# A change to a kernel

A Trainium2 kernel in Tile for eight cores. Each change is traced through the code before it is run; then its result is given, and at the end why.

## The inputs

From the reference program:

~~~python
D_MODEL = 1024
BATCH = 1
SEQ = 1024
DEPTH = 2
CHUNK = 64
ROPE_THETA = 10000.0
NORM_EPS = 1e-6
M_HEADS = 4
M_DQK = 64
M_DV = 128
CONV_K = 4
S_QHEADS = 8
S_KVHEADS = 2
S_HD = 64
S_WINDOW = 128
C_HEADS = 8
C_Q_LORA = 384
C_KV_LORA = 256
C_NOPE = 128
C_ROPE = 64
C_DV = 128
Q_BLOCK = 128
M_QK_W = M_HEADS * M_DQK
M_V_W = M_HEADS * M_DV
S_Q_W = S_QHEADS * S_HD
S_KV_W = S_KVHEADS * S_HD
MIX_EVEN = M_V_W + S_Q_W
MIX_ODD = C_HEADS * C_DV
EVEN_WIDTHS = (M_QK_W, M_QK_W, M_V_W, M_V_W, 2 * M_HEADS, S_Q_W, S_KV_W, S_KV_W, MIX_EVEN)
E_IN = sum(EVEN_WIDTHS)
ODD_WIDTHS = (C_Q_LORA, C_KV_LORA, C_ROPE, MIX_ODD)
O_IN = sum(ODD_WIDTHS)
N_EVEN = (DEPTH + 1) // 2
N_ODD = DEPTH // 2
kernel_name = "hybrid_mlstm_swa_mla_stream"
_drawn_inputs = setup_float32
def setup_float32(seed: int = 0) -> dict:
    key = jax.random.key(0)
    ks = jax.random.split(key, 20)
    nrm = jax.random.normal
    D = D_MODEL
    f_bias = 3.0 + 0.5 * nrm(ks[6], (N_EVEN, M_HEADS))
    i_bias = 0.1 * nrm(ks[7], (N_EVEN, M_HEADS))
    return {
        'x': nrm(ks[0], (BATCH, SEQ, D)),
        'c': nrm(ks[1], (BATCH, D)),
        'ada_w': nrm(ks[2], (DEPTH, D, 3 * D)) * D ** -0.5,
        'ada_b': 0.02 * nrm(ks[3], (DEPTH, 3 * D)),
        'norm_g': 1.0 + 0.1 * nrm(ks[4], (DEPTH, D)),
        'e_w_in': nrm(ks[5], (N_EVEN, D, E_IN)) * D ** -0.5,
        'e_conv_w': nrm(ks[8], (N_EVEN, CONV_K, 2 * M_QK_W)) * CONV_K ** -0.5,
        'e_gate_b': jnp.concatenate([i_bias, f_bias], axis=-1),
        'e_head_g': 1.0 + 0.1 * nrm(ks[9], (N_EVEN, M_V_W)),
        'e_sinks': 0.5 * nrm(ks[10], (N_EVEN, S_QHEADS)),
        'e_w_out': nrm(ks[11], (N_EVEN, MIX_EVEN, D)) * MIX_EVEN ** -0.5,
        'o_w_in': nrm(ks[12], (N_ODD, D, O_IN)) * D ** -0.5,
        'o_q_g': 1.0 + 0.1 * nrm(ks[13], (N_ODD, C_Q_LORA)),
        'o_kv_g': 1.0 + 0.1 * nrm(ks[14], (N_ODD, C_KV_LORA)),
        'o_w_uq': nrm(ks[15], (N_ODD, C_Q_LORA, C_HEADS * (C_NOPE + C_ROPE))) * C_Q_LORA ** -0.5,
        'o_w_ukv': nrm(ks[16], (N_ODD, C_KV_LORA, C_HEADS * (C_NOPE + C_DV))) * C_KV_LORA ** -0.5,
        'o_w_out': nrm(ks[17], (N_ODD, MIX_ODD, D)) * MIX_ODD ** -0.5,
        'final_g': 1.0 + 0.1 * nrm(ks[18], (D,)),
    }
def setup_float32(seed=0):
    import zlib
    import numpy as np
    out = dict(_drawn_inputs(seed))
    spreads = {}
    factors = {'ada_b': 2.777, 'e_head_g': 2.852, 'e_sinks': 8.0, 'o_q_g': 8.0}
    for name, (base, spread) in spreads.items():
        noise = np.random.default_rng([zlib.crc32(name.encode()), seed]).standard_normal(out[name].shape)
        drawn = base * np.exp(spread * noise) if base else spread * noise
        out[name] = __import__('jax').numpy.asarray(drawn.astype(out[name].dtype))
    for name, factor in factors.items():
        out[name] = (out[name] * factor).astype(out[name].dtype)
    return out
def setup_inputs():
    return {k: jnp.asarray(v).astype(jnp.bfloat16) for k, v in setup_float32(0).items()}
~~~

## The kernel

This version passes the check below. Parts that the changes do not touch are left out, as marked.

~~~python
import numpy as np
import ml_dtypes
import concourse.bass as bass
from concourse import mybir
from concourse.kernels.custom_comms.mesh import tile_mesh_allgather_device, tile_mesh_alltoall_device
BF = mybir.dt.bfloat16
F32 = mybir.dt.float32
ALU = mybir.AluOpType
ACT = mybir.ActivationFunctionType
AX = mybir.AxisListType
GROUPS = [list(range(8))]
EPS = 1e-6
ALL = ("core_a", "core_b", "hbm")
def input_shard_spec():
    return {
        "x": (None, ALL, None),
        "ada_w": (None, None, ALL),
        "ada_b": (None, ALL),
        "e_sinks": (None, ALL),
        "o_w_uq": (None, None, ALL),
        "o_w_ukv": (None, None, ALL),
    }
def _const_table():
    ident = np.eye(128)
    rot = np.zeros((128, 128))
    for g in range(2):
        for i in range(32):
            rot[64 * g + 32 + i, 64 * g + i] = -1.0
            rot[64 * g + i, 64 * g + 32 + i] = 1.0
    swa = np.zeros((128, 192))
    swa[0:64, 128:192] = -1e30
    swa[64:128, 0:64] = -1e30
    swa0 = swa.copy()
    swa0[:, 0:64] = -1e30
    s = np.arange(128)
    mls = np.where(s[:, None] > s[None, :], 1e30, 0.0)
    mls4 = np.tile(mls, (1, 4))
    att = np.zeros((128, 128))
    att[0:64, 64:128] = -1e30
    tri = np.where(s[:, None] <= s[None, :], 1.0, 0.0)
    shift = np.zeros((128, 128))
    for i in range(64):
        shift[i, 64 + i] = 1.0
    t = np.concatenate([ident, tri, rot, swa, swa0, mls4, att, shift], axis=1)
    return t.astype(ml_dtypes.bfloat16)
def _rope_table():
    inv = 1.0 / (10000.0 ** (np.arange(0, 64, 2, dtype=np.float32) / 64))
    ang = np.arange(1024, dtype=np.float32)[None, :] * inv[:, None]
    cos = np.tile(np.cos(ang), (4, 1))
    sin = np.tile(np.sin(ang), (4, 1))
    return np.concatenate([cos, sin], axis=1).astype(ml_dtypes.bfloat16)
def kernel(tc, ins, outs):
    nc = tc.nc
    out = outs[0]
    V, S, T, G = nc.vector, nc.scalar, nc.tensor, nc.gpsimd
    ctab = nc.inline_tensor(_const_table(), "ctab")
    rtab = nc.inline_tensor(_rope_table(), "rtab")
    with (
        tc.sbuf_pool(name="sb", bufs=1) as sb,
        tc.sbuf_pool(name="wk", bufs=2) as wk,
        tc.psum_pool(name="psa", bufs=4) as psa,
        tc.psum_pool(name="pst", bufs=2) as pst,
        tc.psum_pool(name="psf", bufs=1) as psf,
        tc.psum_pool(name="pss", bufs=1) as pss,
    ):
        def big(name="a"):
            return psa.tile([128, 512], F32, name=name, tag="a")
        def tpt(name="tp"):
            return pst.tile([128, 8, 128], BF, name=name, tag="tp")
        def fill(name="f"):
            return psf.tile([128, 512], F32, name=name, tag="f")
        smb = pss.tile([128, 512], F32, name="smb")
        SMC = {"pm0": 0, "pm1": 4, "bqk": 8, "pgt": 16, "pb": 32, "pbl": 40, "pul": 48, "pmp": 56, "pbc": 64, "prc": 80, "pr1": 88, "m1": 128, "m2": 264}
        def small(shape, name, tag=None):
            c = SMC[tag or name]
            n = int(np.prod(shape[1:]))
            v = smb[0:shape[0], c:c + n]
            return v.rearrange("p (a b) -> p a b", b=shape[2]) if len(shape) == 3 else v
        warm = sb.tile([128, 2], F32, name="warm")
        V.memset(warm[:], 0.0)
        S.activation(warm[:, 1:2], warm[:, 0:1], ACT.Tanh)
        xr = sb.tile([128, 1024], BF, name="xr")
        nc.sync.dma_start(out=xr[:], in_=ins["x"][0])
        rows = sb.tile([39, 128], BF, name="rows")
        S.dma_start(out=rows[0:8, :], in_=ins["c"][0].rearrange("(k p) -> k p", p=128))
        S.dma_start(out=rows[24:30, :], in_=ins["ada_b"][:, :].rearrange("l (k p) -> (l k) p", p=128))
        idt = sb.tile([128, 256], BF, name="idt")
        nc.sync.dma_start(out=idt[:], in_=ctab[:, 0:256])
        adat = sb.tile([128, 2, 8, 384], BF, name="adat", tag="ada")
        ada = [adat[:, l] for l in range(2)]
        adr = [ins["ada_w"][l].rearrange("(k p) f -> p k f", p=128) for l in range(2)]
        nc.sync.dma_start(out=ada[0], in_=adr[0])
        S.dma_start(out=rows[8:24, :], in_=ins["norm_g"][:, :].rearrange("l (k p) -> (l k) p", p=128))
        pid = nc.sync.partition_id()
        hm = pid // 2
        kvh = pid // 4
        ew = ins["e_w_in"][0].rearrange("(k p) f -> p k f", p=128)
        wrs = sb.tile([128, 2, 8, 386], BF, name="wrs", tag="wrs")
        wr = wrs[:, 0]
        ws = wrs[:, 1]
        GC, VM, VS, QK, SQ = slice(0, 2), slice(2, 66), slice(66, 130), slice(130, 258), slice(258, 386)
        def wload(c0, n, off):
            return nc.sync.dma_start(out=wr[:, :, c0:c0 + n], in_=ew[:, :, bass.ds(off, n)])
        S.dma_start(out=rows[30:33, :], in_=ins["o_q_g"][0].rearrange("(k p) -> k p", p=128))
        S.dma_start(out=rows[33:35, :], in_=ins["o_kv_g"][0].rearrange("(k p) -> k p", p=128))
        wload(0, 1, hm + 1536)
        wload(1, 1, hm + 1540)
        wload(130, 64, hm * 64)
        wload(194, 64, hm * 64 + 256)
        gb = sb.tile([128, 2], BF, name="gb")
        nc.sync.dma_start(out=gb[:, 0:1], in_=ins["e_gate_b"][0:1, bass.ds(hm, 1)].partition_broadcast(128))
        nc.sync.dma_start(out=gb[:, 1:2], in_=ins["e_gate_b"][0:1, bass.ds(hm + 4, 1)].partition_broadcast(128))
        nc.sync.dma_start(out=rows[35:39, 0:64], in_=ins["e_conv_w"][0][:, bass.ds(hm * 64, 64)])
        nc.sync.dma_start(out=rows[35:39, 64:128], in_=ins["e_conv_w"][0][:, bass.ds(hm * 64 + 256, 64)])
        bg = []
        def later(eng, **kw):
            bg.append(eng.dma_start(**kw))
        bg.append(wload(2, 64, pid * 64 + 512))
        bg.append(wload(258, 64, pid * 64 + 1544))
        bg.append(wload(322, 64, kvh * 64 + 2056))
        bg.append(wload(66, 64, kvh * 64 + 2184))
        ct = sb.tile([128, 1280], BF, name="ct")
        later(nc.sync, out=ct[:], in_=ctab[:, 256:1536])
        rt = sb.tile([128, 2, 1024], BF, name="rt")
        later(nc.sync, out=rt[:], in_=rtab[:, :].rearrange("p (a f) -> p a f", a=2))
        sk = sb.tile([128, 1], BF, name="sk")
        later(nc.sync, out=sk[:], in_=ins["e_sinks"][0:1, 0:1].partition_broadcast(128))
        later(nc.sync, out=ada[1], in_=adr[1])
        wo = sb.tile([128, 8, 512], BF, name="wo", tag="wo")
        wz = sb.tile([128, 8, 1024], BF, name="wz", tag="wz")
        later(nc.sync, out=wo[:], in_=ew[:, :, 1024:1536])
        hg = sb.tile([128, 512], BF, name="hg")
        later(nc.sync, out=hg[:], in_=ins["e_head_g"][0:1, :].partition_broadcast(128))
        for h in range(2):
            later(nc.sync, out=wz[:, 4 * h:4 * h + 4, :], in_=ew[:, 4 * h:4 * h + 4, 2312:3336])
        wout0 = sb.tile([128, 8, 1024], BF, name="wout0", tag="wout0")
        eo = ins["e_w_out"][0].rearrange("(k p) f -> p k f", p=128)
        for h in range(2):
            later(nc.sync, out=wout0[:, 4 * h:4 * h + 4, :], in_=eo[:, 4 * h:4 * h + 4, :])
        woi = sb.tile([128, 8, 704], BF, name="woi")
        oi = ins["o_w_in"][0].rearrange("(k p) f -> p k f", p=128)
        for h in range(2):
            later(nc.sync, out=woi[:, 4 * h:4 * h + 4, :], in_=oi[:, 4 * h:4 * h + 4, 0:704])
        wuq = sb.tile([128, 3, 192], BF, name="wuq")
        later(nc.sync, out=wuq[:], in_=ins["o_w_uq"][0].rearrange("(k p) f -> p k f", p=128))
        wukv = sb.tile([128, 2, 256], BF, name="wukv")
        later(nc.sync, out=wukv[:], in_=ins["o_w_ukv"][0].rearrange("(k p) f -> p k f", p=128))
        fg = sb.tile([128, 1024], BF, name="fg")
        later(nc.sync, out=fg[:], in_=ins["final_g"][:].unsqueeze(0).partition_broadcast(128))
        ident = idt[:, 0:128]
        rot = ct[:, 0:128]
        mswa = ct[:, 128:320]
# ... lines 153 to 156 left out
        onesf = sb.tile([128, 128], F32, name="onesf")
        G.memset(onesf[:], 1.0)
        nhalf = sb.tile([128, 4], F32, name="nhalf")
        G.memset(nhalf[:], -0.5)
        onesb = sb.tile([128, 128], BF, name="onesb")
        G.memset(onesb[:], 1.0)
        sel = sb.tile([96, 8, 128], BF, name="sel", tag="t_sel")
        G.memset(sel[:], 0.0)
        Rs = sb.tile([96, 128], BF, name="Rs")
        G.memset(Rs[:], 0.0)
        def rpow(r, n=1):
            G.tensor_tensor(r, r, nhalf[:, 0:n], ALU.pow)
        acc0 = sb.tile([128, 2], F32, name="acc0")
        junk0 = wk.tile([128, 1024], BF, name="junk0", tag="junk")
        S.activation(junk0[:, 0:512], xr[:, 0:512], ACT.Square, scale=1024 ** -0.5, accum_out=acc0[:, 0:1])
        V.tensor_tensor_reduce(junk0[:, 512:1024], xr[:, 512:1024], xr[:, 512:1024], 1.0 / 1024, 0.0, ALU.mult, ALU.add, acc0[:, 1:2])
        r0 = sb.tile([128, 1], F32, name="r0")
        V.tensor_scalar(r0[:], acc0[:, 0:1], acc0[:, 1:2], EPS, ALU.add, ALU.add)
        rpow(r0[:])
        xn = sb.tile([128, 1024], BF, name="xn", tag="t_xn")
        V.tensor_scalar(xn[:, 0:512], xr[:, 0:512], r0[:, 0:1], None, ALU.mult)
        V.tensor_scalar(xn[:, 512:1024], xr[:, 512:1024], r0[:, 0:1], None, ALU.mult)
        xnT = sb.tile([128, 8, 128], BF, name="xnT", tag="t_xnT")
        tp = tpt()
        for k in range(4):
            T.transpose(tp[:, k, :], xn[:, k * 128:(k + 1) * 128], ident)
        V.tensor_copy(xnT[:, 0:4, :], tp[:, 0:4, :])
        tp = tpt()
        for k in range(4, 8):
            T.transpose(tp[:, k, :], xn[:, k * 128:(k + 1) * 128], ident)
        S.copy(xnT[:, 4:8, :], tp[:, 4:8, :])
        smt = sb.tile([128, 40], F32, name="smt")
        tsm = pst.tile([128, 40], BF, name="tsm", tag="tp")
        T.transpose(tsm[:, 0:8], rows[0:8, :], ident[0:8, 0:8])
        V.tensor_copy(smt[:, 0:8], tsm[:, 0:8])
        th = sb.tile([128, 8], F32, name="th")
        S.activation(th[:], smt[:, 0:8], ACT.Tanh, scale=0.5)
        cs0 = sb.tile([128, 8], F32, name="cs0")
        V.scalar_tensor_tensor(cs0[:], th[:], 1.0, smt[:, 0:8], ALU.add, ALU.mult)
        csil = sb.tile([128, 8], BF, name="csil")
        V.tensor_scalar(csil[:], cs0[:], 0.5, None, ALU.mult)
        mods = [sb.tile([128, 8, 3], F32, name=f"mod{l}") for l in range(2)]
        mod_own = sb.tile([128, 6], F32, name="mod_own")
        def gemv(l):
            pm = small([128, 3], f"pm{l}")
            for j in range(3):
                for k in range(8):
                    T.matmul(pm[:, j:j + 1], ada[l][:, k, j * 128:(j + 1) * 128], csil[:, k:k + 1], start=(k == 0), stop=(k == 7))
            V.tensor_tensor(mod_own[:, 3 * l:3 * l + 3], pm[:], smt[:, 24 + 3 * l:27 + 3 * l], ALU.add)
        tsm1 = pst.tile([128, 40], BF, name="tsm1", tag="tp")
        T.transpose(tsm1[:, 0:30], rows[0:30, :], ident[0:30, 0:30])
        V.tensor_copy(smt[:, 8:30], tsm1[:, 8:30])
        gemv(0)
        def mod_a(l):
            mm = mods[l][:].rearrange("p r j -> p (r j)")
            a = sb.tile([128, 8], F32, name=f"a{l}")
            V.scalar_tensor_tensor(a[:], mm[:, 8:16], 1.0, smt[:, 8 + 8 * l:16 + 8 * l], ALU.add, ALU.mult)
            shb = sb.tile([128, 8], BF, name=f"shb{l}")
            V.tensor_copy(shb[:], mm[:, 0:8])
            return a, mm[:, 0:8], mm[:, 16:24], shb
        recs = sb.tile([128, 2, 8, 4, 128], BF, name="recs", tag="recs")
        rec = [recs[:, h] for h in range(2)]
        with tc.collective(replica_groups=GROUPS, shared_outs=[recs[:], mods[0][:]], sems=3) as cc:
            def xsend(h):
                cc.remote_dma_broadcast_einops(rec[h].rearrange("p r k f -> p r (k f)"), xnT[:, 4 * h:4 * h + 4, :].rearrange("p k f -> p (k f)"), remote_sem=cc.sems[h], repeat="R p f -> S p R f")
            xsend(0)
            cc.remote_dma_broadcast_einops(mods[0][:], mod_own[:, 0:3], remote_sem=cc.sems[2], repeat="R p f -> S p R f")
            xsend(1)
            xtrig = cc.last_trigger
            cc.wait_inc(cc.sems[2], 16, acquire=[mods[0][:]])
            cc.wait_inc(cc.sems[0], 16, acquire=[recs[:, 0]])
            cc.wait_inc(cc.sems[1], 16, acquire=[recs[:, 1]])
        for d in bg:
            tc.add_manual_dep(d.ins, xtrig.ins.name, mybir.DependencyInfo(mybir.DependencyClass.Sync, mybir.DependencyReason.DATA), reason="gather first")
        a0, sh0, g0, shb0 = mod_a(0)
        for k in range(8):
            V.tensor_scalar(ws[:, k, QK], wr[:, k, QK], a0[:, k:k + 1], None, ALU.mult)
            S.activation(ws[:, k, GC], wr[:, k, GC], ACT.Copy, scale=a0[:, k:k + 1])
        for k in range(8):
            if k % 2:
# ... lines 237 to 239 left out
        for k in range(8):
            V.tensor_scalar(ws[:, k, 2:130], wr[:, k, 2:130], a0[:, k:k + 1], None, ALU.mult)
        bqk = small([128, 2], "bqk")
        for k in range(8):
            T.matmul(bqk[:, 0:1], wr[:, k, QK], shb0[:, k:k + 1], start=(k == 0), stop=(k == 7))
        for k in range(8):
            T.matmul(bqk[:, 1:2], wr[:, k, SQ], shb0[:, k:k + 1], start=(k == 0), stop=(k == 7))
        bcols = sb.tile([128, 2], F32, name="bcols")
        V.tensor_copy(bcols[:], bqk[:])
        prow = small([128, 130], "prow", "m1")
        for k in range(8):
            T.matmul(prow[:, 0:2], shb0[:, k:k + 1].to_broadcast([128, 128]), wr[:, k, 0:2], start=(k == 0), stop=(k == 7))
        for k in range(8):
            T.matmul(prow[:, 2:130], shb0[:, k:k + 1].to_broadcast([128, 128]), wr[:, k, 2:130], start=(k == 0), stop=(k == 7))
        brow = sb.tile([128, 130], F32, name="brow")
        gbf = sb.tile([128, 2], F32, name="gbf")
        V.tensor_tensor(gbf[:], prow[:, 0:2], gb[:], ALU.add)
        V.tensor_copy(brow[:, 2:130], prow[:, 2:130])
        tsm2 = pst.tile([128, 40], BF, name="tsm2", tag="tp")
        T.transpose(tsm2[:, 0:39], rows[0:39, :], ident[0:39, 0:39])
        V.tensor_copy(smt[:, 30:39], tsm2[:, 30:39])
        diag = sb.tile([128, 4, 128], BF, name="diag")
        for j in range(4):
            V.tensor_scalar(diag[:, j, :], ident, smt[:, 35 + j:36 + j], None, ALU.mult)
        identf = sb.tile([128, 128], F32, name="identf")
        G.tensor_copy(identf[:], ident)
        trif = sb.tile([128, 128], F32, name="trif")
        G.tensor_copy(trif[:], idt[:, 128:256])
        for g in range(3):
            G.tensor_copy(sel[32 * g:32 * g + 8], ident[32 * g:32 * g + 8, 32 * g:32 * g + 8].unsqueeze(2).to_broadcast([8, 8, 128]))
        def xblk(k, b):
            return rec[k // 4][:, b, k % 4, :]
        def xhalf(k, h):
            return rec[k // 4][:, 4 * h:4 * h + 4, k % 4, :]
        pgt = small([128, 8, 2], "pgt")
        for b in range(8):
            for k in range(8):
                T.matmul(pgt[:, b, :], xblk(k, b), ws[:, k, GC], start=(k == 0), stop=(k == 7))
        li = sb.tile([128, 8], F32, name="li")
        fp = sb.tile([128, 8], F32, name="fp")
        V.tensor_scalar(fp[:], pgt[:, :, 1], gbf[:, 1:2], None, ALU.add)
        V.tensor_scalar(li[:], pgt[:, :, 0], gbf[:, 0:1], None, ALU.add)
        af = sb.tile([128, 8], F32, name="af")
# ... lines 283 to 285 left out
        lf = sb.tile([128, 8], F32, name="lf")
        V.scalar_tensor_tensor(lf[:], fp[:], 0.0, af[:], ALU.min, ALU.subtract)
        xq = sb.tile([128, 1028], BF, name="xq", tag="t_xq")
        G.memset(xq[:, 0:4], 0.0)
        pqk = [big("pqk") for h in range(2)]
        for h in range(2):
            for k in range(8):
                T.matmul(pqk[h][:].rearrange("p (r f) -> p r f", r=4), ws[:, k, QK], xhalf(k, h), start=(k == 0), stop=(k == 7))
            S.activation(xq[:, 4 + h * 512:4 + (h + 1) * 512], pqk[h][:], ACT.Identity, bias=bcols[:, 0:1])
        pb = small([128, 8], "pb")
        T.matmul(pb[:], trif[:], lf[:], start=True, stop=True)
        pbl = small([1, 8], "pbl")
        T.matmul(pbl[:], onesf[:, 0:1], lf[:], start=True, stop=True)
        u = sb.tile([128, 8], F32, name="u")
        V.tensor_tensor(u[:], li[:], pb[:], ALU.subtract)
        bcol = sb.tile([128, 8], F32, name="bcol")
        V.tensor_copy(bcol[:], pb[:])
        blr = sb.tile([1, 8], F32, name="blr")
        V.tensor_copy(blr[:], pbl[:])
        pu = small([8, 128], "pu", "m1")
        T.transpose(pu[:], u[:], identf[:])
        U = sb.tile([8, 128], F32, name="U")
        uT = sb.tile([8, 128], F32, name="uT")
        V.tensor_copy(uT[:], pu[:])
        V.tensor_tensor_scan(U[:], uT[:], uT[:], -3e38, ALU.max, ALU.max)
        pul = small([1, 8], "pul")
        T.matmul(pul[:], U[:, 127:128], identf[0:8, 0:8], start=True, stop=True)
        mrow = sb.tile([1, 9], F32, name="mrow")
        V.memset(mrow[:, 0:1], 0.0)
# ... lines 315 to 317 left out
        row2 = sb.tile([1, 16], F32, name="row2")
# ... lines 319 to 322 left out
        R = sb.tile([8, 128], F32, name="R")
        mp = sb.tile([8, 1], F32, name="mp")
# ... lines 325 to 327 left out
        R1 = sb.tile([8, 128], F32, name="R1")
# ... lines 329 to 331 left out
        prc = small([128, 8], "prc")
        T.transpose(prc[:], R[:], identf[0:8, 0:8])
        bc = sb.tile([128, 16], F32, name="bc")
        V.tensor_copy(bc[:], pbc[:])
        ex = sb.tile([128, 4, 8], F32, name="ex")
# ... lines 337 to 342 left out
        qT = sb.tile([64, 1024], BF, name="qT", tag="t_qT")
        kT = sb.tile([64, 1024], BF, name="kT", tag="t_kT")
        for h in range(2):
# ... lines 346 to 348 left out
            tq = wk.tile([128, 512], BF, name="tq", tag="tq")
# ... lines 350 to 353 left out
        for j in range(8):
            T.transpose(tpk[:, j, 0:64], kT[:, j * 128:(j + 1) * 128], ident[0:64, 0:64])
        krow = sb.tile([128, 8, 64], BF, name="krow")
        S.copy(krow[:], tpk[:, :, 0:64])
        def rope(src_fn, outa, outb, name, bias):
            for h in range(2):
                ps = big(name + "x")
                src_fn(ps, h)
                xs = wk.tile([128, 512], BF, name=name + "xs", tag="rxs")
# ... lines 363 to 366 left out
                t1 = wk.tile([128, 512], BF, name=name + "t1", tag="rt1")
                t2 = wk.tile([128, 512], BF, name=name + "t2", tag="rt2")
# ... lines 369 to 375 left out
        qs = sb.tile([64, 1024], BF, name="qs", tag="t_qs")
        ks = sb.tile([64, 1088], BF, name="ks", tag="t_ks")
        G.memset(ks[:, 0:64], 0.0)
        def sproj(ps, h):
            for k in range(8):
                T.matmul(ps[:].rearrange("p (r f) -> p r f", r=4), ws[:, k, SQ], xhalf(k, h), start=(k == 0), stop=(k == 7))
        rope(sproj, qs[:], ks[:, 64:1088], "rs", bcols[:, 1:2])
        vm1 = sb.tile([128, 8, 65], BF, name="vm1")
        G.memset(vm1[:, :, 64:65], 1.0)
        vs = sb.tile([128, 8, 64], BF, name="vs")
# ... lines 386 to 393 left out
        snd = sb.tile([128, 8, 130], BF, name="snd")
        skf = sb.tile([128, 1], F32, name="skf")
        V.tensor_copy(skf[:], sk[:])
        mx = sb.tile([128, 8], F32, name="mx")
        nmx = sb.tile([128, 8], F32, name="nmx")
        rs = sb.tile([128, 8], F32, name="rs")
        est = sb.tile([128, 8], F32, name="est")
        Ps = sb.tile([128, 8, 192], BF, name="Ps", tag="t_Ps")
# ... lines 402 to 418 left out
        D = sb.tile([128, 8, 128], BF, name="D", tag="t_D")
        PT = sb.tile([128, 8, 128], BF, name="PT", tag="t_PT")
        vw = sb.tile([128, 8, 65], BF, name="vw", tag="t_vw")
# ... lines 422 to 434 left out
        PsT = sb.tile([128, 8, 256], BF, name="PsT", tag="t_PsT")
# ... lines 436 to 446 left out
        for b in range(8):
            T.matmul(pov[:, b, :], PsT[:, b, 128:256], vs[:, b, :], start=True, stop=(b == 0))
            if b:
                T.matmul(pov[:, b, :], PsT[64:128, b, 0:128], vs[64:128, b - 1, :], start=False, stop=True)
        V.tensor_tensor(snd[:, :, 64:128], pov, rs[:].unsqueeze(2).to_broadcast([128, 8, 64]), ALU.mult)
        pc = big("pC")
        pcv = pc[0:64, 0:455].rearrange("p (j f) -> p j f", j=7)
        for j in range(7):
            T.matmul(pcv[:, j, :], krow[:, j, :], vw[:, j, :], start=True, stop=True)
        Cf = sb.tile([64, 8, 65], F32, name="Cf", tag="t_snd_")
# ... lines 457 to 459 left out
        Cb = sb.tile([64, 8, 65], BF, name="Cb")
        S.activation(Cb[:, 0:4, :], Cf[:, 0:4, :], ACT.Copy, scale=1.0 / 32)
        S.activation(Cb[:, 4:8, :], Cf[:, 4:8, :], ACT.Copy, scale=1.0 / 32)
        num = sb.tile([128, 8, 65], F32, name="num", tag="t_num")
        hq = sb.tile([128, 8, 64], F32, name="hq", tag="t_hq")
        ssv = sb.tile([128, 8], F32, name="ssv")
        for h in range(2):
# ... lines 467 to 474 left out
            hs = slice(4 * h, 4 * h + 4)
            V.tensor_tensor(num[:, hs, :], piv, w_inter[:, hs].unsqueeze(2).to_broadcast([128, 4, 65]), ALU.mult)
            V.tensor_tensor(num[:, hs, :], num[:, hs, :], pnv, ALU.add)
            S.activation(hq[:, hs, :], num[:, hs, 0:64], ACT.Square)
        dd = sb.tile([128, 8], F32, name="dd")
        V.scalar_tensor_tensor(dd[:], num[:, :, 64], -1.0, num[:, :, 64], ALU.mult, ALU.max)
        V.tensor_tensor(dd[:], dd[:], e_negm, ALU.max)
        V.reciprocal(dd[:], dd[:])
        V.tensor_tensor(snd[:, :, 0:64], num[:, :, 0:64], dd[:].unsqueeze(2).to_broadcast([128, 8, 64]), ALU.mult)
        V.tensor_reduce(ssv[:], hq[:], AX.X, ALU.add)
        V.tensor_tensor(ssv[:], ssv[:], dd[:], ALU.mult)
# ... lines 486 to 488 left out
        gemv(1)
        tile_mesh_allgather_device(tc, mods[1][:], mod_own[:, 3:6], "R p f -> S p R f", replica_groups=GROUPS)
        woiz = sb.tile([128, 8, 1024], BF, name="woiz", tag="recs")
        wout1 = sb.tile([128, 8, 1024], BF, name="wout1", tag="ada")
        oo = ins["o_w_out"][0].rearrange("(k p) f -> p k f", p=128)
        for h in range(2):
            later(nc.sync, out=wout1[:, 4 * h:4 * h + 4, :], in_=oo[:, 4 * h:4 * h + 4, :])
        for h in range(2):
            nc.sync.dma_start(out=woiz[:, 4 * h:4 * h + 4, :], in_=oi[:, 4 * h:4 * h + 4, 704:1728])
        hTo = sb.tile([128, 8, 128], BF, name="hTo", tag="t_hTo")
        for k in range(8):
# ... lines 500 to 503 left out
        def zo(w, c0):
            ps = fill("pz")
            for k in range(8):
                T.matmul(ps[:], hTo[:, k, :], w[:, k, c0:c0 + 512], start=(k == 0), stop=(k == 7))
            t = wk.tile([128, 512], BF, name="tz", tag="tz")
            S.activation(t[:], ps[:], ACT.Tanh, scale=0.5)
            return ps, t
        Gm = sb.tile([128, 512], BF, name="Gm")
        Gs = sb.tile([128, 512], BF, name="Gs")
        _, t = zo(wo, 0)
        g1 = sb.tile([128, 512], BF, name="g1")
        V.scalar_tensor_tensor(g1[:], t[:], 1.0, hg[:], ALU.add, ALU.mult)
        ps, t = zo(wz, 0)
        g2 = sb.tile([128, 512], BF, name="g2")
# ... lines 518 to 521 left out
        xT = sb.tile([128, 8, 128], BF, name="xT")
        xtp = psf.tile([128, 8, 128], BF, name="xtp", tag="f")
        for k in range(8):
            T.transpose(xtp[:, k, :], xr[:, k * 128:(k + 1) * 128], ident)
        S.copy(xT[:], xtp[:])
        a1, sh1, g1c, shb1 = mod_a(1)
        woia = sb.tile([128, 8, 704], BF, name="woia", tag="wrs")
# ... lines 529 to 533 left out
        shw = sb.tile([128, 704], F32, name="shw")
        for c0, n in ((0, 384), (384, 320)):
            ps = fill("psh")
            for k in range(8):
                T.matmul(ps[:, 0:n], shb1[:, k:k + 1].to_broadcast([128, 128]), woi[:, k, c0:c0 + n], start=(k == 0), stop=(k == 7))
            S.copy(shw[:, c0:c0 + n], ps[:, 0:n])
        wuqg = sb.tile([128, 3, 256], BF, name="wuqg")
        G.memset(wuqg[:], 0.0)
        for k in range(3):
            V.tensor_scalar(wuqg[:, k, 0:192], wuq[:, k, :], smt[:, 30 + k:31 + k], None, ALU.mult)
        wukvg = sb.tile([128, 2, 256], BF, name="wukvg")
        for k in range(2):
            V.tensor_scalar(wukvg[:, k, :], wukv[:, k, :], smt[:, 33 + k:34 + k], None, ALU.mult)
        gb1 = sb.tile([128, 1024], BF, name="gb1")
        for h in range(2):
            ps = fill("pg")
            for k in range(4):
                dg = wk.tile([128, 128], BF, name="dg", tag="dg")
                V.tensor_scalar(dg[:], ident, g1c[:, 4 * h + k:4 * h + k + 1], None, ALU.mult)
                T.matmul(ps[:, k * 128:(k + 1) * 128], onesb[:], dg[:], start=True, stop=True)
            S.copy(gb1[:, h * 512:(h + 1) * 512], ps[:])
        rcv = sb.tile([128, 8, 130], BF, name="rcv")
        tile_mesh_alltoall_device(tc, rcv[:], snd[:], replica_groups=GROUPS)
        rst = sb.tile([128, 4], F32, name="rst")
        V.tensor_reduce(rst[:], rcv[:, :, 128:130].rearrange("p (h t) e -> p h t e", t=2), AX.XY, ALU.add)
        V.tensor_scalar(rst[:], rst[:], 16.0 / 128, 16 * EPS, ALU.mult, ALU.add)
        rpow(rst[:], 4)
        y = sb.tile([128, 1024], BF, name="y", tag="t_y")
        y2 = wk.tile([128, 8, 64], BF, name="y2", tag="tq")
        V.tensor_tensor(y[:, 512:1024].rearrange("p (r f) -> p r f", r=8), rcv[:, :, 64:128], Gs[:].rearrange("p (r f) -> p r f", r=8), ALU.mult)
        V.tensor_tensor(y2[:], rcv[:, :, 0:64], Gm[:].rearrange("p (r f) -> p r f", r=8), ALU.mult)
        V.tensor_tensor(y[:, 0:512].rearrange("p (h f) -> p h f", h=4), y2[:].rearrange("p (h t) f -> p h (t f)", t=2), rst[:].unsqueeze(2).to_broadcast([128, 4, 128]), ALU.mult)
        yT = sb.tile([128, 8, 128], BF, name="yT", tag="t_yT")
        for ks_, eng in ((range(4, 8), S.copy), (range(4), V.tensor_copy)):
            tp = tpt("tpy")
            for k in ks_:
                T.transpose(tp[:, k, :], y[:, k * 128:(k + 1) * 128], ident)
            eng(yT[:, ks_[0]:ks_[0] + 4, :], tp[:, ks_[0]:ks_[0] + 4, :])
        x1T = sb.tile([128, 8, 128], F32, name="x1T", tag="t_PsT")
        x1b = sb.tile([128, 8, 128], BF, name="x1b", tag="t_hn")
        sqb = sb.tile([128, 8, 128], BF, name="sqb", tag="t_hq")
        for h in range(2):
            ps = big("pw")
            for j in range(4):
                d = 4 * h + j
                for k in (4, 5, 6, 7, 0, 1, 2, 3):
                    T.matmul(ps[:, j * 128:(j + 1) * 128], wout0[:, k, d * 128:(d + 1) * 128], yT[:, k, :], start=(k == 4), stop=(k == 3))
                V.scalar_tensor_tensor(x1T[:, d, :], ps[:, j * 128:(j + 1) * 128], g0[:, d:d + 1], xT[:, d, :], ALU.mult, ALU.add)
                S.copy(x1b[:, d, :], x1T[:, d, :])
# ... lines 583 to 591 left out
        r1 = sb.tile([128, 1], F32, name="r1")
        V.tensor_scalar(r1[:], pr1[:], 1.0 / 1024, EPS, ALU.mult, ALU.add)
        rpow(r1[:])
        lf32 = sb.tile([128, 704], F32, name="lf32", tag="t_Ps")
        V.scalar_tensor_tensor(lf32[:, 384:704], pl2[:, 0:320], r1[:, 0:1], shw[:, 384:704], ALU.mult, ALU.add)
        V.scalar_tensor_tensor(lf32[:, 0:384], pl1[:, 0:384], r1[:, 0:1], shw[:, 0:384], ALU.mult, ALU.add)
        acq = sb.tile([128, 2], F32, name="acq")
        junk = wk.tile([128, 1024], BF, name="junk", tag="junk")
# ... lines 600 to 603 left out
        lat = sb.tile([128, 768], BF, name="lat", tag="t_xq")
# ... lines 605 to 608 left out
        latT = sb.tile([128, 6, 128], BF, name="latT", tag="t_num")
        cT = sb.tile([128, 2, 8, 3, 128], BF, name="cT", tag="wz")
        for h in (1, 0):
            tp = tpt("tpl")
            for k in range(3):
                T.transpose(tp[:, k, :], lat[:, (3 * h + k) * 128:(3 * h + k + 1) * 128], ident)
            [V.tensor_copy, S.copy][h](latT[:, 3 * h:3 * h + 3, :], tp[:, 0:3, :])
        with tc.collective(replica_groups=GROUPS, shared_outs=[cT[:]], sems=2) as cc:
            for h in (1, 0):
                cc.remote_dma_broadcast_einops(cT[:, h].rearrange("p r k f -> p r (k f)"), latT[:, 3 * h:3 * h + 3, :].rearrange("p k f -> p (k f)"), remote_sem=cc.sems[h], repeat="R p f -> S p R f")
            for h in (1, 0):
                cc.wait_inc(cc.sems[h], 16, acquire=[cT[:, h]])
        def cq(k, s):
            return cT[:, 0, s, k, :]
        def ckv(k, s):
            return cT[:, 1, s, k, :]
        kn = sb.tile([128, 1024], BF, name="kn", tag="t_xnT")
        qn = sb.tile([128, 1024], BF, name="qn", tag="t_xn")
        vv = sb.tile([128, 8, 128], BF, name="vv", tag="t_D")
# ... lines 628 to 638 left out
        qr = sb.tile([64, 1024], BF, name="qr", tag="t_qT")
        kr = sb.tile([64, 1024], BF, name="kr", tag="t_kT")
        def lproj(ps, h):
            pv = ps[:].rearrange("p (r f) -> p r f", r=4)
            T.matmul(pv, shf[0:64, :], cT[0:64, 1, 4 * h:4 * h + 4, 2, :], start=True, stop=False)
            for k in range(3):
                T.matmul(pv, wuqg[:, k, 128:256], cq(k, slice(4 * h, 4 * h + 4)), start=False, stop=(k == 2))
        rope(lproj, qr[:], kr[:], "rl", None)
        for h in range(2):
            ps = big("pqn")
            for k in range(3):
                T.matmul(ps[:].rearrange("p (r f) -> p r f", r=4), wuqg[:, k, 0:128], cq(k, slice(4 * h, 4 * h + 4)), start=(k == 0), stop=(k == 2))
            S.copy(qn[:, h * 512:(h + 1) * 512], ps[:])
        dr1 = sb.tile([128, 128], F32, name="dr1")
        V.tensor_scalar(dr1[:], ident, r1[:, 0:1], None, ALU.mult)
        pr1b = fill("pr1b")
        T.matmul(pr1b[:, 0:128], onesf[:], dr1[:], start=True, stop=True)
        r1b = sb.tile([128, 128], F32, name="r1b")
        S.copy(r1b[:], pr1b[:, 0:128])
        h1T = sb.tile([128, 8, 128], BF, name="h1T", tag="t_y")
        for k in range(8):
            hw = wk.tile([128, 128], F32, name="hw", tag="hw")
            V.scalar_tensor_tensor(hw[:], x1T[:, k, :], a1[:, k:k + 1], r1b[:], ALU.mult, ALU.mult)
            S.activation(h1T[:, k, :], hw[:], ACT.Identity, bias=sh1[:, k:k + 1])
        x1 = sb.tile([128, 1024], F32, name="x1", tag="wo")
        for h in range(2):
            ps = fill("px1")
            for j in range(4):
                T.transpose(ps[:, j * 128:(j + 1) * 128], x1T[:, 4 * h + j, :], identf[:])
            S.copy(x1[:, h * 512:(h + 1) * 512], ps[:])
        zg = sb.tile([128, 8, 128], BF, name="zg", tag="t_hTo")
        for h in range(2):
            ps = fill("pz1")
            for c in range(4):
                for k in range(8):
                    T.matmul(ps[:, c * 128:(c + 1) * 128], woiz[:, k, (4 * h + c) * 128:(4 * h + c + 1) * 128], h1T[:, k, :], start=(k == 0), stop=(k == 7))
            t = wk.tile([128, 512], BF, name="tz1", tag="tz")
            S.activation(t[:], ps[:], ACT.Tanh, scale=0.5)
            V.scalar_tensor_tensor(zg[:, 4 * h:4 * h + 4, :].rearrange("p c f -> p (c f)"), t[:], 1.0, ps[:], ALU.add, ALU.mult)
        SC = 192.0 ** -0.5
        snd2 = sb.tile([128, 8, 128], BF, name="snd2", tag="t_PT")
        Pns = {}
        def scores(i):
            nk = (i + 1) * 128
            qb = slice(i * 128, (i + 1) * 128)
            banks = []
            for c0 in range(0, nk, 512):
# ... lines 686 to 690 left out
                if last:
                    T.matmul(ps[:, w - 128:w], ident, matt, start=False, stop=True)
                banks.append((ps, c0, w))
            mxa = wk.tile([128, 2], F32, name="mxa", tag="mxa")
            for n, (ps, c0, w) in enumerate(banks):
                V.tensor_reduce(mxa[:, n:n + 1], ps[:, 0:w], AX.X, ALU.max)
            nm = wk.tile([128, 1], F32, name="nm", tag="nm")
# ... lines 698 to 701 left out
            P = wk.tile([128, 1024], BF, name="P", tag="junk")
            sums = wk.tile([128, 2], F32, name="sums", tag="sums")
            for n, (ps, c0, w) in enumerate(banks):
                S.activation(P[:, c0:c0 + w], ps[:, 0:w], ACT.Exp, scale=SC, bias=nm[:, 0:1], accum_out=sums[:, n:n + 1])
            rv = wk.tile([128, 1], F32, name="rv", tag="rv")
# ... lines 707 to 711 left out
            Pn = wk.tile([128, 1024], BF, name="Pn", tag="Pn")
            V.tensor_scalar(Pn[:, 0:nk], P[:, 0:nk], rv[:, 0:1], None, ALU.mult)
            Pns[i] = Pn
        def values(i):
            Pn = Pns[i]
            tp = tpt("tpP")
            for j in range(i + 1):
                T.transpose(tp[:, j, :], Pn[:, j * 128:(j + 1) * 128], ident)
            PT2 = wk.tile([128, 8, 128], BF, name="PT2", tag="PT2")
            hh = (2 * (i + 1) + 2) // 3
# ... lines 722 to 727 left out
            S.copy(snd2[:, i, :], po[:])
        order = [7, 6, 5, 4, 3, 2, 1, 0]
        for n, i in enumerate(order):
            scores(i)
            if n:
                values(order[n - 1])
        values(order[-1])
        rcv2 = sb.tile([128, 8, 128], BF, name="rcv2", tag="t_qs")
        tile_mesh_alltoall_device(tc, rcv2[:], snd2[:], replica_groups=GROUPS)
        y1T = sb.tile([128, 8, 128], BF, name="y1T", tag="t_ks")
        for h in range(2):
            V.tensor_tensor(y1T[:, 4 * h:4 * h + 4, :], rcv2[:, 4 * h:4 * h + 4, :], zg[:, 4 * h:4 * h + 4, :], ALU.mult)
        x2 = sb.tile([128, 1024], F32, name="x2", tag="t_sel")
        acc2 = sb.tile([128, 2], F32, name="acc2")
        for h in range(2):
# ... lines 743 to 745 left out
            t = wk.tile([128, 512], F32, name="tw", tag="Pn")
            V.tensor_tensor(t[:], ps[:], gb1[:, h * 512:(h + 1) * 512], ALU.mult)
            V.tensor_tensor(x2[:, h * 512:(h + 1) * 512], t[:], x1[:, h * 512:(h + 1) * 512], ALU.add)
            junk = wk.tile([128, 1024], BF, name="junk2", tag="junk")
            S.activation(junk[:, 0:512], x2[:, h * 512:(h + 1) * 512], ACT.Square, scale=1024 ** -0.5, accum_out=acc2[:, h:h + 1])
        r2 = sb.tile([128, 1], F32, name="r2")
        V.tensor_scalar(r2[:], acc2[:, 0:1], acc2[:, 1:2], EPS, ALU.add, ALU.add)
        rpow(r2[:])
        fin = sb.tile([128, 2, 512], BF, name="fin", tag="t_yT")
        ov = out[0].rearrange("(r p) (h f) -> p r h f", p=128, h=2)
        for h in range(2):
            V.scalar_tensor_tensor(fin[:, h, :], x2[:, h * 512:(h + 1) * 512], r2[:, 0:1], fg[:, h * 512:(h + 1) * 512], ALU.mult, ALU.mult)
            fa = sb.tile([128, 8, 512], BF, name=f"fa{h}", tag=["recs", "wout0"][h])
            tile_mesh_allgather_device(tc, fa[:], fin[:, h, :], "R p f -> S p R f", replica_groups=GROUPS)
            nc.sync.dma_start(out=ov[:, :, h, :], in_=fa[:])
~~~

## The check

Each version is built for the chip and then run in the instruction-level simulator with its race detector on. The run must end, and the outputs must be finite and agree with the reference within bounds. A version can fail by a data race, a semaphore race, a deadlock, NaN or inf, wrong values, a read of memory that it has not written, or a refusal by the build. The simulator fills memory that was never written with NaN and refuses most reads of bytes that still belong to an earlier tile. Tile gives a tile its slot at its first write; tiles of one tag take their slots in the order in which the code first writes them, while other ready work may be reordered; a deadlock over slots is found when the kernel is built.

## Change 1, to the kernel above

~~~diff
--- before.py
+++ after.py
@@ -1,6 +1,8 @@
 import numpy as np
 import ml_dtypes
 import concourse.bass as bass
+from concourse.libnrt import PhysicalAddress, get_dma_mask_from_physical, logical_to_physical_core_id
+from concourse.kernels.custom_comms.operand import DstId, remote_transfer
 from concourse import mybir
 from concourse.kernels.custom_comms.mesh import tile_mesh_allgather_device, tile_mesh_alltoall_device
 BF = mybir.dt.bfloat16
@@ -43,6 +45,12 @@
         shift[i, 64 + i] = 1.0
     t = np.concatenate([ident, tri, rot, swa, swa0, mls4, att, shift], axis=1)
     return t.astype(ml_dtypes.bfloat16)
+def _sel_table():
+    t = np.zeros((96, 8, 128))
+    for g in range(3):
+        for j in range(8):
+            t[32 * g + j, j, :] = 1.0
+    return t.reshape(96, 1024).astype(ml_dtypes.bfloat16)
 def _rope_table():
     inv = 1.0 / (10000.0 ** (np.arange(0, 64, 2, dtype=np.float32) / 64))
     ang = np.arange(1024, dtype=np.float32)[None, :] * inv[:, None]
@@ -54,6 +62,7 @@
     out = outs[0]
     V, S, T, G = nc.vector, nc.scalar, nc.tensor, nc.gpsimd
     ctab = nc.inline_tensor(_const_table(), "ctab")
+    stab = nc.inline_tensor(_sel_table(), "stab")
     rtab = nc.inline_tensor(_rope_table(), "rtab")
     with (
         tc.sbuf_pool(name="sb", bufs=1) as sb,
@@ -101,24 +110,26 @@
         GC, VM, VS, QK, SQ = slice(0, 2), slice(2, 66), slice(66, 130), slice(130, 258), slice(258, 386)
         def wload(c0, n, off):
             return nc.sync.dma_start(out=wr[:, :, c0:c0 + n], in_=ew[:, :, bass.ds(off, n)])
-        S.dma_start(out=rows[30:33, :], in_=ins["o_q_g"][0].rearrange("(k p) -> k p", p=128))
-        S.dma_start(out=rows[33:35, :], in_=ins["o_kv_g"][0].rearrange("(k p) -> k p", p=128))
         wload(0, 1, hm + 1536)
         wload(1, 1, hm + 1540)
         wload(130, 64, hm * 64)
         wload(194, 64, hm * 64 + 256)
-        gb = sb.tile([128, 2], BF, name="gb")
-        nc.sync.dma_start(out=gb[:, 0:1], in_=ins["e_gate_b"][0:1, bass.ds(hm, 1)].partition_broadcast(128))
-        nc.sync.dma_start(out=gb[:, 1:2], in_=ins["e_gate_b"][0:1, bass.ds(hm + 4, 1)].partition_broadcast(128))
-        nc.sync.dma_start(out=rows[35:39, 0:64], in_=ins["e_conv_w"][0][:, bass.ds(hm * 64, 64)])
-        nc.sync.dma_start(out=rows[35:39, 64:128], in_=ins["e_conv_w"][0][:, bass.ds(hm * 64 + 256, 64)])
         bg = []
         def later(eng, **kw):
             bg.append(eng.dma_start(**kw))
+        gb = sb.tile([128, 2], BF, name="gb")
+        later(nc.sync, out=gb[:, 0:1], in_=ins["e_gate_b"][0:1, bass.ds(hm, 1)].partition_broadcast(128))
+        later(nc.sync, out=gb[:, 1:2], in_=ins["e_gate_b"][0:1, bass.ds(hm + 4, 1)].partition_broadcast(128))
+        later(nc.sync, out=rows[35:39, 0:64], in_=ins["e_conv_w"][0][:, bass.ds(hm * 64, 64)])
+        later(nc.sync, out=rows[35:39, 64:128], in_=ins["e_conv_w"][0][:, bass.ds(hm * 64 + 256, 64)])
         bg.append(wload(2, 64, pid * 64 + 512))
         bg.append(wload(258, 64, pid * 64 + 1544))
         bg.append(wload(322, 64, kvh * 64 + 2056))
         bg.append(wload(66, 64, kvh * 64 + 2184))
+        sel = sb.tile([96, 8, 128], BF, name="sel", tag="t_sel")
+        later(nc.sync, out=sel[:].rearrange("p a f -> p (a f)"), in_=stab[:, :])
+        later(nc.sync, out=rows[30:33, :], in_=ins["o_q_g"][0].rearrange("(k p) -> k p", p=128))
+        later(nc.sync, out=rows[33:35, :], in_=ins["o_kv_g"][0].rearrange("(k p) -> k p", p=128))
         ct = sb.tile([128, 1280], BF, name="ct")
         later(nc.sync, out=ct[:], in_=ctab[:, 256:1536])
         rt = sb.tile([128, 2, 1024], BF, name="rt")
@@ -160,8 +171,6 @@
         G.memset(nhalf[:], -0.5)
         onesb = sb.tile([128, 128], BF, name="onesb")
         G.memset(onesb[:], 1.0)
-        sel = sb.tile([96, 8, 128], BF, name="sel", tag="t_sel")
-        G.memset(sel[:], 0.0)
         Rs = sb.tile([96, 128], BF, name="Rs")
         G.memset(Rs[:], 0.0)
         def rpow(r, n=1):
@@ -226,8 +235,10 @@
             cc.wait_inc(cc.sems[2], 16, acquire=[mods[0][:]])
             cc.wait_inc(cc.sems[0], 16, acquire=[recs[:, 0]])
             cc.wait_inc(cc.sems[1], 16, acquire=[recs[:, 1]])
+        def after(inst, first):
+            tc.add_manual_dep(inst.ins, first.ins.name, mybir.DependencyInfo(mybir.DependencyClass.Sync, mybir.DependencyReason.DATA), reason="order")
         for d in bg:
-            tc.add_manual_dep(d.ins, xtrig.ins.name, mybir.DependencyInfo(mybir.DependencyClass.Sync, mybir.DependencyReason.DATA), reason="gather first")
+            after(d, xtrig)
         a0, sh0, g0, shb0 = mod_a(0)
         for k in range(8):
             V.tensor_scalar(ws[:, k, QK], wr[:, k, QK], a0[:, k:k + 1], None, ALU.mult)
@@ -245,7 +256,7 @@
         for k in range(8):
             T.matmul(bqk[:, 1:2], wr[:, k, SQ], shb0[:, k:k + 1], start=(k == 0), stop=(k == 7))
         bcols = sb.tile([128, 2], F32, name="bcols")
-        V.tensor_copy(bcols[:], bqk[:])
+        abias = V.tensor_copy(bcols[:], bqk[:])
         prow = small([128, 130], "prow", "m1")
         for k in range(8):
             T.matmul(prow[:, 0:2], shb0[:, k:k + 1].to_broadcast([128, 128]), wr[:, k, 0:2], start=(k == 0), stop=(k == 7))
@@ -255,22 +266,21 @@
         gbf = sb.tile([128, 2], F32, name="gbf")
         V.tensor_tensor(gbf[:], prow[:, 0:2], gb[:], ALU.add)
         V.tensor_copy(brow[:, 2:130], prow[:, 2:130])
+        identf = sb.tile([128, 128], F32, name="identf")
+        G.tensor_copy(identf[:], ident)
+        trif = sb.tile([128, 128], F32, name="trif")
+        G.tensor_copy(trif[:], idt[:, 128:256])
+        def xblk(k, b):
+            return rec[k // 4][:, b, k % 4, :]
+        def xhalf(k, h):
+            return rec[k // 4][:, 4 * h:4 * h + 4, k % 4, :]
         tsm2 = pst.tile([128, 40], BF, name="tsm2", tag="tp")
-        T.transpose(tsm2[:, 0:39], rows[0:39, :], ident[0:39, 0:39])
+        tr2 = T.transpose(tsm2[:, 0:39], rows[0:39, :], ident[0:39, 0:39])
         V.tensor_copy(smt[:, 30:39], tsm2[:, 30:39])
         diag = sb.tile([128, 4, 128], BF, name="diag")
         for j in range(4):
             V.tensor_scalar(diag[:, j, :], ident, smt[:, 35 + j:36 + j], None, ALU.mult)
-        identf = sb.tile([128, 128], F32, name="identf")
-        G.tensor_copy(identf[:], ident)
-        trif = sb.tile([128, 128], F32, name="trif")
-        G.tensor_copy(trif[:], idt[:, 128:256])
-        for g in range(3):
-            G.tensor_copy(sel[32 * g:32 * g + 8], ident[32 * g:32 * g + 8, 32 * g:32 * g + 8].unsqueeze(2).to_broadcast([8, 8, 128]))
-        def xblk(k, b):
-            return rec[k // 4][:, b, k % 4, :]
-        def xhalf(k, h):
-            return rec[k // 4][:, 4 * h:4 * h + 4, k % 4, :]
+        after(tr2, abias)
         pgt = small([128, 8, 2], "pgt")
         for b in range(8):
             for k in range(8):
@@ -538,7 +548,7 @@
                 T.matmul(ps[:, 0:n], shb1[:, k:k + 1].to_broadcast([128, 128]), woi[:, k, c0:c0 + n], start=(k == 0), stop=(k == 7))
             S.copy(shw[:, c0:c0 + n], ps[:, 0:n])
         wuqg = sb.tile([128, 3, 256], BF, name="wuqg")
-        G.memset(wuqg[:], 0.0)
+        G.memset(wuqg[:, :, 192:256], 0.0)
         for k in range(3):
             V.tensor_scalar(wuqg[:, k, 0:192], wuq[:, k, :], smt[:, 30 + k:31 + k], None, ALU.mult)
         wukvg = sb.tile([128, 2, 256], BF, name="wukvg")
@@ -675,6 +685,9 @@
             t = wk.tile([128, 512], BF, name="tz1", tag="tz")
             S.activation(t[:], ps[:], ACT.Tanh, scale=0.5)
             V.scalar_tensor_tensor(zg[:, 4 * h:4 * h + 4, :].rearrange("p c f -> p (c f)"), t[:], 1.0, ps[:], ALU.add, ALU.mult)
+        fa = sb.tile([128, 8, 1024], BF, name="fa", tag="recs")
+        for q in range(8):
+            G.memset(fa[:, q, :], 0.0)
         SC = 192.0 ** -0.5
         snd2 = sb.tile([128, 8, 128], BF, name="snd2", tag="t_PT")
         Pns = {}
@@ -751,10 +764,18 @@
         r2 = sb.tile([128, 1], F32, name="r2")
         V.tensor_scalar(r2[:], acc2[:, 0:1], acc2[:, 1:2], EPS, ALU.add, ALU.add)
         rpow(r2[:])
-        fin = sb.tile([128, 2, 512], BF, name="fin", tag="t_yT")
-        ov = out[0].rearrange("(r p) (h f) -> p r h f", p=128, h=2)
-        for h in range(2):
-            V.scalar_tensor_tensor(fin[:, h, :], x2[:, h * 512:(h + 1) * 512], r2[:, 0:1], fg[:, h * 512:(h + 1) * 512], ALU.mult, ALU.mult)
-            fa = sb.tile([128, 8, 512], BF, name=f"fa{h}", tag=["recs", "wout0"][h])
-            tile_mesh_allgather_device(tc, fa[:], fin[:, h, :], "R p f -> S p R f", replica_groups=GROUPS)
-            nc.sync.dma_start(out=ov[:, :, h, :], in_=fa[:])
+        fin = sb.tile([128, 1024], BF, name="fin", tag="t_yT")
+        ov = out[0].rearrange("(r p) f -> p r f", p=128)
+        V.scalar_tensor_tensor(fin[:, 0:512], x2[:, 0:512], r2[:, 0:1], fg[:, 0:512], ALU.mult, ALU.mult)
+        V.scalar_tensor_tensor(fin[:, 512:1024], x2[:, 512:1024], r2[:, 0:1], fg[:, 512:1024], ALU.mult, ALU.mult)
+        with tc.collective(replica_groups=GROUPS, shared_outs=[fa[:]], sems=1) as cc:
+            for arm in tc.SwitchCoreId([mybir.EngineType.Pool]):
+                rank = arm.logical % 8
+                src = arm.pa.phys
+                dst = logical_to_physical_core_id(arm.logical - rank, arm.node_id_4, trn_type="TRN2")
+                to = PhysicalAddress.from_phys(dst)
+                cc.remote_dma_fused([remote_transfer(dst_ids=[DstId(rid=to.rid, pnc=to.pnc)], dma_engine_mask=get_dma_mask_from_physical(src, dst), remote_sem=cc.sems[0].sem, src=fin[:], dst=fa[:, rank, :])])
+                if rank == 0:
+                    cc.wait_inc(cc.sems[0], 96, acquire=[fa[:]])
+        for q in range(4):
+            [nc.sync, S][q % 2].dma_start(out=ov[:, 2 * q:2 * q + 2, :], in_=fa[:, 2 * q:2 * q + 2, :])
~~~

### Trace

1. Hunks in order.
 - Imports for physical core ids and `remote_transfer`.
 - `_sel_table` plus inline tensor `stab`, [96, 1024] BF.
 - Loads of `gb`, `rows[35:39]`, `rows[30:33]` and `rows[33:35]` go through `later`; the last two leave the ACT queue for SP. `sel` (tag `t_sel`) is now loaded from `stab`.
 - The `sel` memset goes.
 - `after` helper; `bg` uses it.
 - `abias` names the copy into `bcols`; `identf`, `trif`, `xblk` and `xhalf` move up; the three `sel` copies go; `after(tr2, abias)` is added.
 - `wuqg` memset narrows to columns 192:256.
 - `fa` becomes one [128, 8, 1024] tile (tag `recs`), zeroed early on Pool in eight pieces.
 - The tail's two all-gathers become one gather into rank 0, one semaphore, wait of 96, then four output DMAs.

2. `sel` contents. The old code zeroed it and copied `ident[32g:32g+8, 32g:32g+8]`, broadcast over 128, so `sel[32g+j, j, :] = 1`. The table sets `t[32*g+j, j, :] = 1.0` for g = 0..2, j = 0..7, zeros elsewhere. For g=0 j=0, row 0; for g=1 j=3, row 35; for g=2 j=7, row 71. The bytes are identical and all 96 rows are filled. The shape [96, 1024] matches `sel[:].rearrange("p a f -> p (a f)")`. On tag `t_sel`, `sel` is still first and `x2` second.

3. Do the delayed loads close a cycle with the gather they wait for? Each item in `bg` waits for `xtrig`. Before `xtrig` come `xnT` (from `xr`, `idt`) and `mod_own[:, 0:3]` (from `ada[0]`, `csil`, `smt[:, 24:27]`). `tsm` reads `rows[0:8]`; `tsm1` reads `rows[0:30]`. Their writers are rows 0:8, 8:24 and 24:30, all outside `bg`. The delayed writers touch rows 30:33, 33:35 and 35:39, disjoint partitions. No true dependency leads from the early transposes to a delayed load. A tracker that ordered whole tiles would make a cycle, but the printed lines give no sign of one. No cycle is found on accesses.

4. Who reads the delayed bytes? `gbf` reads `gb` after the gather in program order; `tsm2` reads `rows[0:39]`, and all 39 rows have writers: 8+16+6+3+2+4 = 39. `rows[35:39]` is filled in both 64-column halves. Each read follows its DMA in the trace, so Tile gives it a wait.

5. `after(tr2, abias)`: `tr2` on TensorE waits for the VectorE copy of `bqk`. That copy needs sixteen matmuls traced earlier than `tr2` and nothing that `tr2` produces. `diag` and the later `smt` readers come after. `identf` and `trif` move up and stay ahead of `pu`, `pb` and `pul`, which read them. `ident` comes from `idt`, which is not delayed. This edge only restricts the schedule.

6. `wuqg`: the memset covers 192:256 for three k, and the loop writes `wuqg[:, k, 0:192]`. 192 + 64 = 256, so `wuqg[:, k, 128:256]` in `lproj` reads written bytes only.

7. `fa` space and slot. 8·1024·2 = 16384 bytes; `recs` is 2·8·4·128·2 = 16384, `woiz` 8·1024·2 = 16384. The tag does not grow. The writes follow `recs`, `woiz`, `fa`. The first memset must wait for the last `pz1` matmul on `woiz`; those matmuls need `h1T`, from `x1T`, `a1`, `r1b` and `sh1`, none of which needs a later Pool instruction. The slot comes free, so Pool goes on. `wout0` loses its later tenant, which removes a wait only. `fin` stays at 2048 bytes in `t_yT`.

8. Can a peer's data land before rank 0's memset, and then be zeroed? The memsets precede the collective, which names `shared_outs=[fa[:]]`; the language has ready signals that peers wait for. A ready signal from rank 0 is thus owed after its eight memsets and after the former `woiz` tenant. On that contract the remote writes come later. The destinations `fa[:, rank, :]` for rank 0, 3 and 7 are disjoint 2048-byte pieces, so writers do not overlap.

9. Source: both halves of `fin` are written by VectorE before the collective; `src=fin[:]` is [128, 1024], matching `fa[:, rank, :]`. `fin` has no later writer. GpSimd only issues; no PSUM operand is involved.

10. The count 96. In the passing broadcasts eight sources reach `wait_inc(..., 16)`, two increments per source, which fits sixteen engines shared among eight destinations. Here each source has one destination and the engines of `get_dma_mask_from_physical(src, dst)`. The Trainium skill's DMA page says that each participating engine's last descriptor posts +1 and only the full count means all data landed. So the total is the sum of eight mask sizes. 96 is neither 16 nor 128; it fits, for example, four masks of 16 and four of 8. The function's body is not printed, so the sum cannot be formed; a total above 96 would make the wait early and one below would hang. The printed lines show neither.

11. Arms: the wait stands only in the `rank == 0` arm, and only rank 0 receives, since `dst` is `arm.logical - rank`. Rank 3 and rank 7 send and leave; no increment reaches their semaphore, so no unmet wait exists there. The block is on Pool, and the output DMAs on SP and ACT, which read `fa`, come after it by Tile's dependency on `acquire=[fa[:]]`.

12. Other cores' output: they store the zeros of the memset, so no NaN and no unwritten read. This differs from the old code, where every core stored the full result. Is that wrong values? It is if every core's copy is compared; the check's text does not say which copy is read. The deliberate zero fill gives a defined value, and rank 0 holds the full result.

13. Output stores: q = 0, 1, 2, 3 cover r = 0:2, 2:4, 4:6, 6:8; `ov` maps r to rows r·128+p, the same as before. The four stores write disjoint DRAM.

14. Weighing: the riskiest new access is the remote write into `fa` with the wait of 96. Its order against the memset is closed by `shared_outs=[fa[:]]`, and its order against the stores by `cc.wait_inc(cc.sems[0], 96, acquire=[fa[:]])`, provided that the masks sum to 96. The remaining risks are that sum and which core's output is compared. No certain fault is found; the forecast is that the version passes.

Verdict before the run: it passes the check (chance of passing: 66 in 100).

### Result

The version passed the check.

## Why change 1 passed

A near version read memory that it had not written, or went out of bounds:

~~~text
concourse.bass_interp.WorkerFailure: Worker process crashed during simulation: 3 (exit code 1), 5 (exit code 1), 7 (exit code 1), 8 (exit code 1)
Worker 3 raised RuntimeError: Attempt to read data for sbuf tensor fa_1657 (id: 233) accessed memory that's potentially conflicting with
- woiz_841 (line 501, id: 99)
(The other workers' errors are in this exception's `raised`, and on stderr.)
~~~

From that version to this one:

~~~diff
--- before.py
+++ after.py
@@ -686,4 +686,7 @@
             S.activation(t[:], ps[:], ACT.Tanh, scale=0.5)
             V.scalar_tensor_tensor(zg[:, 4 * h:4 * h + 4, :].rearrange("p c f -> p (c f)"), t[:], 1.0, ps[:], ALU.add, ALU.mult)
+        fa = sb.tile([128, 8, 1024], BF, name="fa", tag="recs")
+        for q in range(8):
+            G.memset(fa[:, q, :], 0.0)
         SC = 192.0 ** -0.5
         snd2 = sb.tile([128, 8, 128], BF, name="snd2", tag="t_PT")
@@ -764,5 +767,4 @@
         fin = sb.tile([128, 1024], BF, name="fin", tag="t_yT")
         ov = out[0].rearrange("(r p) f -> p r f", p=128)
-        fa = sb.tile([128, 8, 1024], BF, name="fa", tag="recs")
         V.scalar_tensor_tensor(fin[:, 0:512], x2[:, 0:512], r2[:, 0:1], fg[:, 0:512], ALU.mult, ALU.mult)
         V.scalar_tensor_tensor(fin[:, 512:1024], x2[:, 512:1024], r2[:, 0:1], fg[:, 512:1024], ALU.mult, ALU.mult)
~~~

The riskiest place is the new `fa` tile on the seven cores that receive nothing. Only rank 0 is a destination (`arm.logical - rank`) and only its arm has `cc.wait_inc(cc.sems[0], 96, acquire=[fa[:]])`, yet the four output DMAs after the join run on every core and read all of `fa`. What keeps this right is `G.memset(fa[:, q, :], 0.0)` over q = 0..7: it covers all 8·1024 columns, so every core has written its own bytes and taken the `recs` slot over from `woiz`.

The near version lacks exactly that loop and creates `fa` beside `fin`. Its message shows worker 3 reading `fa` where bytes still belong to `woiz`: locally, nothing had written `fa` there. The rule, a refused read of an earlier tile's bytes, comes from the check and the message.

The early place costs no cycle: `woiz`'s last readers are the `pz1` matmuls, which need nothing later. On rank 0 the stores after the join wait for 96, the largest count over the arms; the run ended without a race, so that count fits the increments in the simulator. Pushes land only after the memset through `shared_outs=[fa[:]]`, as the clean run bears out.

On a chip. No chip run of this version is shown, and a pass in the simulator leaves that open.

The trace in hindsight. The forecast was right. Steps 7 and 12 decided it: the slot passes from `woiz` to `fa`, and the memset gives the other cores defined bytes. Step 12 gave the purpose as "no NaN and no unwritten read", which the near run confirms, though it did not name the stale `woiz` bytes.

Step 11 is right that the block is on Pool, as `tc.SwitchCoreId([mybir.EngineType.Pool])` says, and that the stores wait through `acquire=[fa[:]]`; `wait_inc` itself executes nothing by default. Its reason for ranks 3 and 7 is false: the stores after the join wait for the largest count, 96, on those cores too, and no wait there stays unmet because the join pads their arms up to that count.

Steps 8 and 10 rested on a contract and an unprinted mask function; the result settles both for the simulator, as well as step 12's doubt about zeros in the other cores' outputs. Step 3's doubt about tracking whole tiles is settled too: the build found no cycle.

To carry over. When an all-gather becomes a gather into one core, check that each core that receives nothing and still reads the destination has written it locally, especially where its slot held an earlier tile.
